# A change to a kernel

A Trainium2 kernel in raw Bass. Each change is traced through the code before it is run; then its result is given, and at the end why.

## The inputs

From the reference program:

~~~python
D_MODEL = 1024
BATCH = 1
SEQ = 1024
DEPTH = 1
DEC_BATCH = 8
DEC_SEQ = 1
PAST_LEN = 256
PAGE_SIZE = 128
N_META = 16
N_HEADS_A = 4
DH_QK = 64
DV_A = 2 * DH_QK
W_A = N_HEADS_A * DV_A
QK_W = N_HEADS_A * 2 * DH_QK
W_C = D_MODEL - W_A
CONV_WIDTH = 3
D_MIX = W_A + W_C
D_PROJ = 2 * QK_W + W_A + 3 * W_C
SPLITS = [QK_W, 2 * QK_W, 2 * QK_W + W_A, 2 * QK_W + W_A + W_C, 2 * QK_W + W_A + 2 * W_C]
N_BUCKETS = 32
MAX_EXACT = N_BUCKETS // 2
MAX_DISTANCE = 128
N_GROUPS = 4
EXPERTS_PER_GROUP = 8
N_EXPERTS = N_GROUPS * EXPERTS_PER_GROUP
TOP_K = 2
D_FF = 256
Q_BLOCK = 128
EPS = 1e-5
NEG_INF = -1e30
ATTN_SCALE = DH_QK ** -0.5
kernel_name = "hymba_diffattn_shortconv_hiermoe_step"
_drawn_inputs = setup_inputs
def setup_inputs(seed: int = 0) -> dict:
    key = jax.random.key(seed)
    ks = jax.random.split(key, 32)
    f32 = jnp.float32
    n_pages = PAST_LEN // PAGE_SIZE
    n_pool = (DEC_BATCH * n_pages * 5) // 4
    nrm = lambda kk, shape, scale=1.0: jax.random.normal(kk, shape, f32) * scale
    gain = lambda kk, shape: 1.0 + 0.02 * jax.random.normal(kk, shape, f32)
    page_table = jax.random.permutation(ks[5], n_pool)[:DEC_BATCH * n_pages]
    page_table = page_table.reshape(DEC_BATCH, n_pages).astype(jnp.int32)
    return {
        "x_prompt": nrm(ks[0], (BATCH, SEQ, D_MODEL)),
        "x_sample": nrm(ks[1], (DEC_BATCH, DEC_SEQ, D_MODEL)),
        "cache_k": nrm(ks[2], (DEPTH, n_pool, PAGE_SIZE, N_HEADS_A, 2, DH_QK)),
        "cache_v": nrm(ks[3], (DEPTH, n_pool, PAGE_SIZE, N_HEADS_A, DV_A)),
        "state_conv": nrm(ks[4], (DEPTH, DEC_BATCH, CONV_WIDTH - 1, W_C)),
        "page_table": page_table,
        "meta_tokens": nrm(ks[6], (N_META, D_MODEL)),
        "rel_bias": nrm(ks[7], (N_BUCKETS, N_HEADS_A), 0.5),
        "w_in": nrm(ks[8], (DEPTH, D_MODEL, D_PROJ), D_MODEL ** -0.5),
        "w_out": nrm(ks[9], (DEPTH, D_MIX, D_MODEL), D_MIX ** -0.5),
        "norm_attn": gain(ks[10], (DEPTH, D_MODEL)),
        "norm_ffn": gain(ks[11], (DEPTH, D_MODEL)),
        "lambda_q1": nrm(ks[12], (DEPTH, DH_QK), 0.1),
        "lambda_k1": nrm(ks[13], (DEPTH, DH_QK), 0.1),
        "lambda_q2": nrm(ks[14], (DEPTH, DH_QK), 0.1),
        "lambda_k2": nrm(ks[15], (DEPTH, DH_QK), 0.1),
        "attn_subln": gain(ks[16], (DEPTH, DV_A)),
        "conv_w": nrm(ks[17], (DEPTH, CONV_WIDTH, W_C), CONV_WIDTH ** -0.5),
        "conv_norm": gain(ks[18], (DEPTH, W_C)),
        "router_group": nrm(ks[19], (DEPTH, D_MODEL, N_GROUPS), D_MODEL ** -0.5),
        "router_expert": nrm(ks[20], (DEPTH, D_MODEL, N_EXPERTS), D_MODEL ** -0.5),
        "w_gate": nrm(ks[21], (DEPTH, N_EXPERTS, D_MODEL, D_FF), D_MODEL ** -0.5),
        "w_up": nrm(ks[22], (DEPTH, N_EXPERTS, D_MODEL, D_FF), D_MODEL ** -0.5),
        "w_down": nrm(ks[23], (DEPTH, N_EXPERTS, D_FF, D_MODEL), D_FF ** -0.5),
        "norm_final": gain(ks[24], (D_MODEL,)),
    }
def setup_inputs(seed=0):
    import zlib
    import numpy as np
    out = dict(_drawn_inputs(seed))
    spreads = {}
    factors = {'attn_subln': 3.165,
     'norm_final': 8.15,
     'norm_ffn': 3.5,
     'lambda_q2': 5.648,
     'conv_norm': 5.926}
    for name, (base, spread) in spreads.items():
        noise = np.random.default_rng([zlib.crc32(name.encode()), seed]).standard_normal(out[name].shape)
        drawn = base * np.exp(spread * noise) if base else spread * noise
        out[name] = __import__('jax').numpy.asarray(drawn.astype(out[name].dtype))
    for name, factor in factors.items():
        out[name] = (out[name] * factor).astype(out[name].dtype)
    return out
~~~

## The kernel

This version passes the check below. Parts that the changes do not touch are left out, as marked.

~~~python
from contextlib import ExitStack
import math
import numpy as np
import concourse.bass as bass
from concourse import mybir
F32 = mybir.dt.float32
F32R = mybir.dt.float32r
I32 = mybir.dt.int32
ALU = mybir.AluOpType
ACT = mybir.ActivationFunctionType
AX = mybir.AxisListType
P = 128
D = 1024
SEQ, META, DEC = 1024, 16, 8
TOK = META + SEQ + DEC
PROMPT = META + SEQ
NT = -(-TOK // P)
# ... lines 18 to 26 left out
NE, NG, EPG = 32, 4, 8
# ... lines 28 to 35 left out
CB = 96
OV = -(-TOK // CB) - 1
XB = 22
MAXB = NE + XB
# ... lines 40 to 48 left out
    cols, at = [], {}
    def put(name, a):
        a = np.broadcast_to(np.asarray(a, np.float32), (P, np.shape(a)[-1]))
        at[name] = (sum(c.shape[1] for c in cols), a.shape[1])
# ... lines 53 to 76 left out
def step_kernel(nc, I, O):
# ... lines 78 to 89 left out
    with ctx:
        cursor = [nc.sbuf_base + (-nc.sbuf_base) % 64]
        def at(name, shape, dt, offset):
            return nc.alloc_sbuf_tensor_at(name, shape, dt, offset=offset)
# ... lines 94 to 98 left out
        def keep(name, shape, dt=F32):
            size = 4 * int(np.prod(shape[1:]))
            return at(name, shape, dt, region(size))
# ... lines 102 to 105 left out
        cst = keep("cst", [P, NCST])
        NFIRST = P + 4 * NT
        def C(name, rows=P):
            a, n = CAT[name]
            return cst[0:rows, a:a + n]
        ssq = keep("ssq", [P, NT])
        rstd = keep("rstd", [P, NT])
        lamw = keep("lamw", [P, 8])
        rel33 = keep("rel33", [NE + 1, H])
        conv_w = keep("conv_w_T", [P, CJ, 3])
        conv_g = keep("conv_g_T", [P, CJ])
        subln = keep("subln", [P, P])
        cssq = keep("cssq", [P, NT])
        crstd = keep("crstd", [P, NT])
        mean_eps = keep("mean_eps", [P, NT])
        stT = keep("stT", [P, CJ, 2 * DEC])
        utail = keep("utail", [P, CJ, 10])
        logits = keep("logits", [P, NT, NG + NE])
        o_keys = region(512)
        s_keys = at("s_keys", [P, PAGES, DEC * H * 2], F32, o_keys)
        pages_sb = keep("pages_sb", [1, DEC * PAGES], I32)
# ... lines 127 to 129 left out
        ust = keep("ust", [P, UB, 20])
        hst = keep("hst", [P, 2, 4])
        gate_w = keep("gate_w", [P, 2, NT])
        addr = keep("addr", [P, 2 * NT], I32)
        slot_tok = keep("slot_tok", [P, MAXB], I32)
        xlist = keep("xlist", [P, XB + 1], I32)
        idx_cur = keep("idx_cur", [P, 4], I32)
        fst = keep("fst", [P, 4, 4])
# ... lines 138 to 144 stand in the diff
        TB = 4 * TOK + 32
        n_hi = at("n_hi", [P, KC, TOK], F32R, r0)
        n_lo = at("n_lo", [P, KC, TOK], F32R, r0 + 33536)
        r_w = r0 + 67072
        r_p = [r0 + 83456, r0 + 96448]
        r_vc = r0 + 109440
        r_kt = r0 + 113664
        r_st = r0 + 118272
        r_sc = r0 + 127488
        r_at = r0 + 144128
        r_on = r0 + 148736
        r_o = r0 + 149760
        r_c = r0 + 166528
        r_cv = r0 + 183296
# ... lines 159 to 172 left out
        o_n = at("o_n", [P, 2, P], F32, r_on)
# ... lines 174 to 206 left out
        pj = [bank(f"pj{i}") for i in range(6)]
# ... lines 208 to 221 left out
            def did(ins):
                ins.then_inc(s, 1)
                n[0] = n[0] + 1
                return n[0]
# ... lines 226 to 238 left out
        s_step = sem("s_step")
# ... lines 240 to 349 left out
        ROW_TILES = [(0, 4), (4, 8), (8, 9)]
# ... lines 351 to 427 left out
        def store_rows(sp, kind, h):
# ... lines 429 to 431 left out
            part = slice(P * h, P * (h + 1))
# ... lines 433 to 435 left out
            sp.dma_start(rows[0:P * (NT - 1), part].rearrange("(i p) c -> p i c", p=P), src[:, 0:NT - 1, :]).then_inc(s, 16)
            sp.dma_start(rows[P * (NT - 1):PROMPT, part], src[0:TAIL, NT - 1, :]).then_inc(s, 16)
            sp.dma_start(samp[:, part], src[TAIL:TAIL + DEC, NT - 1, :]).then_inc(s, 16)
# ... lines 439 to 571 left out
        def low_w(eng, n):
            eng.wait_ge(s_whi, n + 1)
            w = w_slot(n)
            eng.tensor_tensor(w_lo[w][:], w_raw[w][:], w_hi[w][:].bitcast(F32), ALU.subtract).then_inc(s_wlo, 1)
        def dve_low_wo(dve, m):
            hi, lo = (wc_hi, wc_lo) if m < 4 else (wa_hi, wa_lo)
            dve.wait_ge(s_whi, NB + m + 1)
            dve.tensor_tensor(lo[:, m % 4, :], wo_raw[m][:], hi[:, m % 4, :].bitcast(F32), ALU.subtract).then_inc(s_wol, 1)
# ... lines 580 to 590 left out
        def pool_split(pool, i, what):
# ... lines 592 to 596 left out
            pool.tensor_tensor(lo[:, i % 2, :, 0:M], src[:, :, cols(i)], hi[:, i % 2, :, 0:M].bitcast(F32), ALU.subtract).then_inc(s_csl, 1)
        def pool_ad(pool, did):
            pool.memset(c_ssum[:], 0.0).then_inc(s_cadd, 1)
            pool.wait_ge(s_first, 16)
            for i in range(NT):
# ... lines 602 to 605 left out
                pool.tensor_tensor(rstd[0:M, i:i + 1], mean_eps[0:M, i:i + 1], C("mhalf", M)[:, 0:1], ALU.pow).then_inc(s_rstd, 1)
            pool.wait_ge(s_wlo, 3)
            low_w(pool, 3)
            for s in range(SLOTS):
# ... lines 610 to 620 left out
                if s == S_CSUM + 1:
# ... lines 622 to 625 left out
                    pool.tensor_tensor(crstd[:], mean_eps[:], C("mhalf")[:, 0:NT], ALU.pow).then_inc(s_crstd, 1)
                if (i := tile_at(s, L_H)) is not None:
# ... lines 628 to 631 left out
                    pool.tensor_tensor(hst[0:M, i % 2, 2:3], hst[0:M, i % 2, 1:2], C("mhalf", M)[:, 0:1], ALU.pow).then_inc(s_hrstd, 1)
# ... lines 633 to 649 left out
        def act_evac(act, g):
# ... lines 651 to 654 left out
            part = slice(t0, t0 + tn)
            act.wait_ge(s_ch, g + 1)
            if kind == "V":
                act.activation(v_cur[:, part], src, ACT.Copy).then_inc(s_eva, 1)
            elif kind == "K":
                act.activation(kT[h % 2][:, part], src, ACT.Copy).then_inc(s_eva, 1)
            elif kind == "Q":
                act.activation(qT[h % 2][:, part], src, ACT.Copy, scale=DH ** -0.5).then_inc(s_eva, 1)
            else:
                if h >= 1 and c == 0:
                    act.wait_ge(s_cadd, h + 1)
                act.activation(hcv[:, part], src, ACT.Copy).then_inc(s_eva, 1)
# ... lines 667 to 674 left out
        def act_rows(act, kind, h):
# ... lines 676 to 680 left out
            for q, (t0, t1) in enumerate(ROW_TILES):
                M = P if t0 < 8 else LAST
                b = used_bank(act, kind, h, q)
                act.activation(dst[0:M, t0:t1, :], b[0:M, 0:P * (t1 - t0)].rearrange("p (t c) -> p t c", c=P), ACT.Copy).then_inc(s_be, 1)
# ... lines 685 to 699 left out
        def act_ad(act):
# ... lines 701 to 725 left out
            for c in range(3):
                a, b = 512 * c, min(GW, 512 * c + 512)
                act.wait_ge(s_bias, c + 1)
                act.activation(g_sb[:, a:b], pj[2 + c][0:H, 0:b - a], ACT.Copy).then_inc(s_gsb, 1)
# ... lines 730 to 732 left out
            act.activation(lamw[:, 2:4], lamw[:, 0:2], ACT.Exp).then_inc(s_lexp, 1)
            act.wait_ge(s_stT, 1)
            act.activation(stT[:].rearrange("p j s -> p (j s)"), pj[5][:, 0:CJ * 2 * DEC], ACT.Copy).then_inc(s_stT, 1)
# ... lines 736 to 740 left out
            for s in range(SLOTS):
# ... lines 742 to 802 left out
                if (t := unit_at(s, 1)) is not None:
# ... lines 804 to 808 left out
                    act.activation(junk_o[0:M, :], pj[4 + t % 2][0:M, 0:P], ACT.Square, accum_out=ust[0:M, t % UB, 15:16]).then_inc(s_osq, 1)
# ... lines 810 to 874 left out
        def pe_row_group(pe, kind, h, q):
# ... lines 876 to 879 left out
            t0, t1 = ROW_TILES[q]
# ... lines 881 to 884 left out
        def pe_flip(pe, h, q):
            pe.wait_ge(s_strin, 16 * (h + 1))
            b = use_bank(pe, "f", h, q)
            pe.matmul(b[:, 0:384], C("flip"), st_raw[:, 384 * q:384 * (q + 1)], start=True, stop=True).then_inc(s_b, 1)
# ... lines 889 to 946 left out
        def pe_ad(pe):
# ... lines 948 to 958 left out
            for c in range(3):
                a, b = 512 * c, min(GW, 512 * c + 512)
                pe.matmul(pj[2 + c][0:H, 0:b - a], rel33[:], hot_sb[:, a:b], start=True, stop=True).then_inc(s_bias, 1)
# ... lines 962 to 1084 left out
        def dve_conv(dve, did, h):
            def settle():
                dve.wait_ge(s_step, did.n[0])
# ... lines 1088 to 1098 left out
        def dve_combine(dve, did, t):
            def settle():
                dve.wait_ge(s_step, did.n[0])
# ... lines 1102 to 1111 left out
        def dve_scores(dve, did, s):
# ... lines 1113 to 1130 left out
            dve.wait_ge(s_step, did.n[0])
            dve.tensor_scalar(ust[0:M, x, 8:10], ust[0:M, x, 6:8], -1.0, None, ALU.mult).then_inc(s_nmx, 1)
        def dve_on(dve, t):
# ... lines 1134 to 1138 left out
            dve.scalar_tensor_tensor(o_n[0:M, t % 2, :], pj[4 + t % 2][0:M, 0:P], ust[0:M, x, 19:20], subln[0:M, :], ALU.mult, ALU.mult).then_inc(s_on, 1)
        def dve_ad(dve, did):
            did(dve.memset(rel33[NE:NE + 1, :], -BIG))
            did(dve.memset(u_ext[:, 0:2], 0.0))
            dve.wait_ge(s_step, did.n[0])
# ... lines 1144 to 1153 left out
            for i in range(NT):
# ... lines 1155 to 1157 left out
                for b in range(2):
                    dve.wait_ge(s_nhi, 2 * i + b + 1)
                    dve.tensor_tensor(n_lo[:, 4 * b:4 * b + 4, cols(i)], tp[b][:].rearrange("p (c t) -> p c t", c=4)[:, :, 0:M],
                                      n_hi[:, 4 * b:4 * b + 4, cols(i)].bitcast(F32), ALU.subtract).then_inc(s_nlo, 1)
# ... lines 1162 to 1167 left out
            dve.wait_ge(s_step, did.n[0])
# ... lines 1169 to 1173 left out
            dve.scalar_tensor_tensor(lamw[:, 4:5], lamw[:, 3:4], -LAM_INIT, lamw[:, 2:3], ALU.add, ALU.subtract).then_inc(s_lam, 1)
            dve.wait_ge(s_lam, 3)
            dve.wait_ge(s_bias, 3)
            for s in range(SLOTS):
# ... lines 1178 to 1197 left out
                if (i := tile_at(s, L_T)) is not None:
# ... lines 1199 to 1203 left out
                    for b in range(2):
                        part = slice(512 * b, 512 * (b + 1))
                        dve.scalar_tensor_tensor(xr[i % 2][0:M, part], pj[b][0:M, :], crstd[0:M, i:i + 1], xr[i % 2][0:M, part],
                                                 ALU.mult, ALU.add).then_inc(s_t, 1)
                if (i := tile_at(s, L_H)) is not None:
# ... lines 1209 to 1216 left out
                    for b in range(2):
                        part = slice(512 * b, 512 * (b + 1))
                        dve.tensor_tensor(h_sb[0:M, i % 2, part], pj[2 + b][0:M, :], xr[i % 2][0:M, part], ALU.add).then_inc(s_hx, 1)
# ... lines 1220 to 1237 left out
                if (i := tile_at(s, L_LG)) is not None:
                    M = ROWS[i]
                    if i == 0:
                        dve.wait_ge(s_fill, 16 * XB)
                    dve.wait_ge(s_lg, i + 1)
                    dve.tensor_copy(logits[0:M, i, :], pj[4][0:M, 0:NG + NE]).then_inc(s_lge, 1)
# ... lines 1244 to 1288 left out
        def dve_page(dve, did, n):
# ... lines 1290 to 1293 left out
            dve.wait_ge(s_step, did.n[0])
            dve.tensor_reduce(s_keys[:, g, 8 * b:8 * b + 8], prod[:].rearrange("p (g d) -> p g d", d=DH), AX.X, ALU.add).then_inc(s_pair, 1)
            dve.wait_ge(s_pair, n + 1)
        def pe_sample(pe, s):
# ... lines 1298 to 1303 left out
            elif s == S_WEIGHTS:
# ... lines 1305 to 1307 left out
                pe.matmul(smp[0:DEC * H, 256:257], C("pair", NS), p64[:, PAST:PAST + 1], start=True, stop=True).then_inc(s_smp, 1)
# ... lines 1309 to 1316 left out
        def dve_sample(dve, did, s):
            def settle():
                dve.wait_ge(s_step, did.n[0])
# ... lines 1320 to 1352 left out
        def dve_sample_weights(dve, did):
            dve.wait_ge(s_e64, 1)
            did(dve.reciprocal(st64[:, 5:6], st64[:, 4:5]))
            did(dve.scalar_tensor_tensor(st64[:, 6:7], C("odd", NS), lamw[0:NS, 4:5], C("even", NS), ALU.mult, ALU.add))
            dve.wait_ge(s_step, did.n[0])
            did(dve.tensor_tensor(st64[:, 7:8], st64[:, 5:6], st64[:, 6:7], ALU.mult))
            dve.wait_ge(s_step, did.n[0])
# ... lines 1360 to 1363 left out
        def act_sample(act):
            act.wait_ge(s_p64, 1)
            act.activation(p64[:], p64[:], ACT.Exp, bias=st64[:, 3:4], accum_out=st64[:, 4:5]).then_inc(s_e64, 1)
        def pool_sample_root(pool, did):
# ... lines 1368 to 1370 left out
            pool.tensor_tensor(st32[:, 3:4], st32[:, 2:3], C("mhalf", DEC * H)[:, 0:1], ALU.pow).then_inc(s_r32, 1)
        RD = 4
        e_at = [r0 + 83456, r0, r0 + 24576, r0 + 49152]
        e_raw = [at(f"e_raw{r}", [P, 3, 2048], F32, e_at[r]) for r in range(RD)]
        e_lo = [at(f"e_lo{r}", [P, 3, 2048], F32R, e_at[r]) for r in range(RD)]
        e_hig = [at("e_hig0", [P, 2, 2048], F32R, r_o), at("e_hig1", [P, 2, 2048], F32R, r_cv)]
        e_hid = [at("e_hid0", [P, 2048], F32R, r_o + 16384), at("e_hid1", [P, 2048], F32R, r0 + 108032)]
        xg = [at(f"xg{r}", [P, D], F32, r_sc + 4096 * r + 128 * (r // 2)) for r in range(RD)]
        xT_hi = at("xT_hi", [P, 2, KC, CB], F32R, r_o + 24576)
        xT_lo = at("xT_lo", [P, 2, KC, CB], F32R, r0 + 73728)
        yo = at("yo", [P, 2, D], F32, r0 + 116224)
# ... lines 1382 to 1384 left out
        hT_lo = at("hT_lo", [P, 2, CB], F32R, r_at + 3072)
        def e_hi(par, q):
            return e_hig[par][:, q, :] if q < 2 else e_hid[par][:]
        grp = at("grp", [P, 3, NT, NG], F32, r_on)
# ... lines 1389 to 1395 stand in the diff
        lem = at("lem", [P, NT, NE], F32, r_t + 4608)
        eq = at("eq", [P, NT, NE], F32, r_t + 5760)
        slot_f = at("slot_f", [P, NE], F32, r_t + 6912)
        mark = at("mark", [P, NT + 2, NE], F32R, r_w + 6656)
        beforeR = at("beforeR", [P, P], F32R, r_w + 8064)
        onesR = at("onesR", [P, P], F32R, r_w + 8576)
# ... lines 1402 to 1412 stand in the diff
        S_EARLY = S_D + 2 * (NT - 1) + 3
        s_rx = sem("s_rx")
        s_re = sem("s_re")
        s_mark = sem("s_mark")
        s_rank = sem("s_rank")
        s_ph = sem("s_ph")
        TE = NT - 2
        rank_ps = pj[5][:, 0:(NT + 1) * NE].rearrange("p (t e) -> p t e", e=NE)
        s_pm = sem("s_pm")
        s_slots = sem("s_slots")
        def spread(ap, dims):
            return bass.AP(tensor=ap.tensor, offset=ap.offset, ap=[list(ap.ap[0])] + dims)
        def both(ap, dims):
            return spread(ap, [[0, 2]] + dims)
        def each(ap, n, inner):
            return spread(ap, [[1, n], [0, inner]])
        def over_rows(ap, outer, n):
            return spread(ap, [[0, outer], [1, n]])
        def route_top2(dve, did, t0, t1):
            def do(ins):
                did(ins)
                dve.wait_ge(s_step, did.n[0])
            T = t1 - t0
            dve.wait_ge(s_lge, t1)
            g, e = logits[:, t0:t1, 0:NG], logits[:, t0:t1, NG:NG + NE]
            code = C("code")
            def first_max(vals, n, m, v, tmp):
                do(dve.tensor_reduce(m, vals, AX.X, ALU.max))
                do(dve.tensor_tensor(tmp, vals, each(m, T, n), ALU.is_equal))
                do(dve.tensor_tensor(tmp, tmp, over_rows(code, T, n), ALU.mult))
                do(dve.tensor_reduce(v, tmp, AX.X, ALU.max))
# ... lines 1444 to 1447 left out
            first_max(g, NG, gs[:, 0, t0:t1], gs[:, 1, t0:t1], grp[:, 0, t0:t1])
            dve.tensor_tensor(grp[:, 1, t0:t1], g, each(gs[:, 0, t0:t1], T, NG), ALU.subtract).then_inc(s_rx, 1)
            do(dve.tensor_tensor(eq[:, t0:t1], over_rows(C("codeg"), T, NE), each(gs[:, 1, t0:t1], T, NE), ALU.not_equal))
            do(dve.scalar_tensor_tensor(lem[:, t0:t1], eq[:, t0:t1], -BIG, e, ALU.mult, ALU.add))
            for c in range(2):
                first_max(lem[:, t0:t1], NE, ms[:, c, t0:t1], ev[:, c, t0:t1], eq[:, t0:t1])
                do(dve.tensor_tensor(hot2[:, c, t0:t1], over_rows(code, T, NE), each(ev[:, c, t0:t1], T, NE), ALU.is_equal))
                if c == 0:
                    do(dve.scalar_tensor_tensor(lem[:, t0:t1], hot2[:, 0, t0:t1], -3.0 * BIG, lem[:, t0:t1], ALU.mult, ALU.add))
            if t1 == NT:
                do(dve.tensor_tensor(eq[:, t0:t1], hot2[:, 0, t0:t1], hot2[:, 1, t0:t1], ALU.add))
                dve.tensor_tensor(mark[:, 1 + t0:1 + t1, :], eq[:, t0:t1], each(C("valid")[:, t0:t1], T, NE), ALU.mult).then_inc(s_mark, 1)
            else:
                dve.tensor_tensor(mark[:, 1 + t0:1 + t1, :], hot2[:, 0, t0:t1], hot2[:, 1, t0:t1], ALU.add).then_inc(s_mark, 1)
            dve.tensor_tensor(gs[:, 2, t0:t1], ms[:, 1, t0:t1], ms[:, 0, t0:t1], ALU.subtract).then_inc(s_rx, 1)
            tokens(dve, did, t0, t1)
        def tokens(dve, did, t0, t1):
            T = t1 - t0
            dve.wait_ge(s_step, did.n[0])
            for c in range(2):
                did(dve.tensor_tensor(block_tok[:, c, t0:t1], hot2[:, c, t0:t1], each(C("token1")[:, t0:t1], T, NE), ALU.mult))
        def route_rank(dve, did, t0, t1):
            T = t1 - t0
            dve.wait_ge(s_rank, 1 if t0 == 0 else 2)
# ... lines 1472 to 1483 stand in the diff
                dve.wait_ge(s_step, did.n[0])
# ... lines 1485 to 1491 stand in the diff
            do(dve.tensor_copy(slot_tok[0:CB, 0:NE], slot_f[0:CB, :]))
            dve.sem_inc(s_slots, 1)
        def route_more(dve, did, n):
            def do(ins):
# ... lines 1496 to 1511 stand in the diff
                do(dve.tensor_reduce(rk[:, 1, c], big_x[:], AX.X, ALU.add))
            elif n == 4:
                for c in range(2):
# ... lines 1515 to 1529 stand in the diff
                    if j >= 2:
# ... lines 1531 to 1537 stand in the diff
                    part = slice(XB // 2 * b, XB // 2 * (b + 1))
                    do(dve.tensor_tensor(xl[:], each(C("iota128")[:, part], XB // 2, NE), over_rows(upto, XB // 2, NE), ALU.is_ge))
                    do(dve.tensor_reduce(xlf[:, part], xl[:], AX.X, ALU.add))
            elif n == 11:
                do(dve.tensor_scalar(xlf[:, 0:XB], xlf[:, 0:XB], float(NE - 1), None, ALU.min))
                do(dve.tensor_copy(xlf[:, XB:XB + 1], nxs[:, 1, 2 * NE - 1:2 * NE]))
# ... lines 1544 to 1573 stand in the diff
            out = pj[5][:, 0:(NT + 1) * NE]
            pe.matmul(out, onesR[:], mark[:, 0:NT + 1, :].rearrange("p t e -> p (t e)"), start=True, stop=False)
            for t in range(TE):
                pe.matmul(out[:, NE * (t + 2):], onesR[:], spread(mark[:, t + 1, :], [[0, NT - 1 - t], [1, NE]]),
                          start=False, stop=False, skip_group_check=True)
            pe.matmul(out, beforeR[:], mark[:, 1:NT + 2, :].rearrange("p t e -> p (t e)"), start=False, stop=True).then_inc(s_rank, 1)
        def pe_r(pe):
            pe.wait_ge(s_t, 2 * NT)
            for c in range(2):
                pe.wait_ge(s_ph, c + 1)
                for t in range(TE):
                    pe.matmul(pj[1][0:CB, 0:NE], place_hot[:, c, t, :], block_tok[:, c, t, :], start=(c + t == 0), stop=False)
            pe.wait_ge(s_mark, 3)
            out = pj[5][:, 0:(NT + 1) * NE]
            for t in range(TE, NT):
                pe.matmul(out[:, NE * (t + 1):], onesR[:], spread(mark[:, t + 1, :], [[0, NT - t], [1, NE]]),
# ... lines 1590 to 1592 left out
            for c in range(2):
                pe.wait_ge(s_ph, 2 + c + 1)
                for t in range(TE, NT):
                    ins = pe.matmul(pj[1][0:CB, 0:NE], place_hot[:, c, t, :], block_tok[:, c, t, :], start=False, stop=(c == 1 and t == NT - 1))
            ins.then_inc(s_pm, 1)
        def pe_more(pe, n):
            for j in (n - 7, n - 6):
# ... lines 1600 to 1606 stand in the diff
        s_lo = [sem(f"s_lo{q}") for q in range(3)]
        s_idx = sem("s_idx")
        s_xg = [sem(f"s_xg{i}") for i in range(RD)]
        s_xt = sem("s_xt")
        s_xthi = sem("s_xthi")
# ... lines 1612 to 1625 left out
        gu_bank, ht_bank, dn = [pj[0], pj[1]], pj[3], [pj[4], pj[5]]
        y_rows = y_dram.rearrange("(p b) c -> p b c", b=MAXB)
        def after(n, k):
            return not isinstance(n, int) or n >= k
        def turn(n):
            return n // RD + 1 if isinstance(n, int) else n - NE + NE // RD + 1
        def yturn(n):
            return n // 2 if isinstance(n, int) else n - NE + NE // 2
        def load_piece(sp, n, q, r, m, expert):
            if not isinstance(n, int):
                sp.wait_ge(s_dn, n)
            elif n >= RD:
                sp.wait_ge(s_dn if q == 2 else s_gu, n - RD + 1)
            w = I[("w_gate", "w_up", "w_down")[q]][0]
            if q < 2:
                src = w[bass.ds(expert, 1)].rearrange("a (p k) f -> p (a k f)", p=P)
                dst = e_raw[r][:, q, :]
            else:
                src = w[bass.ds(expert, 1)].rearrange("a (f p) c -> p (a f) c", p=P)
                dst = e_raw[r][:, q, :].rearrange("p (f c) -> p f c", f=2)
# ... lines 1646 to 1650 left out
        def high(act, n, q, r, par):
            act.wait_ge(s_er[3 * r + q], 16 * turn(n))
            if after(n, 2):
                act.wait_ge(s_dn if q == 2 else s_gu, n - 1)
            act.activation(e_hi(par, q), e_raw[r][:, q, :], ACT.Copy).then_inc(s_hi[q], 1)
# ... lines 1656 to 1667 stand in the diff
            pool.indirect_dma_start(xg[r][0:CB, :], None, hn_dram, bass.IndirectOffsetOnAxis(ap=slot_tok[0:CB, n:n + 1], axis=0),
                                    bounds_check=TOK - 1, oob_is_err=False).then_inc(s_xg[r], 16)
        def gather_more(pool, n, r):
            pool.wait_ge(s_xt, 2 * n)
            pool.tensor_copy(idx_cur[0:CB, r:r + 1], slot_tok[0:CB, bass.ds(n, 1)]).then_inc(s_idx, 1)
# ... lines 1673 to 1676 left out
        def pe_xt(pe, n, r):
            pe.wait_ge(s_xg[r], 16 * turn(n))
            rows = xg[r][0:CB, :].rearrange("s (p k) -> s k p", k=KC)
            for q in range(2):
                if after(n, 1):
                    pe.wait_ge(s_xtlo, 2 * n + q - 1)
                for c in range(4):
                    ins = pe.transpose(xb[q][:, CB * c:CB * (c + 1)], rows[:, 4 * q + c, :], C("ident")[0:CB, 0:CB])
# ... lines 1685 to 1691 left out
        def dve_xt(dve, n, par):
            for q in range(2):
                dve.wait_ge(s_xthi, 2 * n + q + 1)
                dve.tensor_tensor(xT_lo[:, par, 4 * q:4 * q + 4, :].rearrange("p c t -> p (c t)"), xb[q][:, 0:4 * CB],
                                  xT_hi[:, par, 4 * q:4 * q + 4, :].rearrange("p c t -> p (c t)").bitcast(F32), ALU.subtract).then_inc(s_xtlo, 1)
        def pe_gu(pe, n, r, par, k0, k1):
            if k0 == 0:
                pe.wait_ge(s_xtlo, 2 * n + 2)
                pe.wait_ge(s_lo[0], n + 1)
                pe.wait_ge(s_lo[1], n + 1)
                if after(n, 2):
                    pe.wait_ge(s_hh, n - 1)
            for k in range(k0, k1):
                for a, (x, w) in enumerate(((xT_hi, e_hig[par]), (xT_hi, e_lo[r]), (xT_lo, e_hig[par]))):
# ... lines 1706 to 1731 left out
        def dve_ht(dve, n):
            dve.wait_ge(s_hthi, n + 1)
            dve.tensor_tensor(hT_lo[:].rearrange("p f t -> p (f t)"), ht_bank[:, 0:2 * CB], hT_hi[:].rearrange("p f t -> p (f t)").bitcast(F32),
                              ALU.subtract).then_inc(s_htlo, 1)
        def pe_dn(pe, n, r, par):
            pe.wait_ge(s_htlo, n + 1)
            pe.wait_ge(s_lo[2], n + 1)
# ... lines 1739 to 1747 left out
        def y_half(eng, n, par, b):
# ... lines 1749 to 1751 left out
            part = slice(512 * b, 512 * (b + 1))
            if b == 0:
                eng.activation(yo[0:CB, par, part], dn[b][0:CB, :], ACT.Copy).then_inc(s_y0, 1)
            else:
                eng.tensor_copy(yo[0:CB, par, part], dn[b][0:CB, :]).then_inc(s_y1, 1)
        def more_blocks(eng, body):
            eng.wait_ge(s_slots, 2)
            extra = eng.value_load(xlist[0:1, XB:XB + 1], min_val=0, max_val=XB)
            with eng.Fori(0, XB) as x:
                with eng.If(x < extra):
                    body(NE + x, RD - 1, 1, x)
        def sp_m(sp):
# ... lines 1764 to 1770 left out
            for n in range(NE):
                if n + RD < NE:
                    for q in (1, 0):
                        load_piece(sp, n + RD, q, n % RD, n // RD + 1, n + RD)
                if n >= 1 and n + RD - 1 < NE:
                    load_piece(sp, n + RD - 1, 2, (n - 1) % RD, (n - 1) // RD + 1, n + RD - 1)
# ... lines 1777 to 1788 left out
        def pool_m(pool, did):
            pool.wait_ge(s_slots, 1)
            for w in range(2):
                pool.wait_ge(s_hst[w], 16 * (5 - w))
                pool.wait_ge(s_hnst[w], 16 * (5 - w))
            for n in range(3):
                gather(pool, n, n)
# ... lines 1796 to 1810 stand in the diff
                    store_block(act, n - 2, n % 2)
                if 0 <= n - 1 < NE:
                    act_ht(act, n - 1)
                if 2 <= n < NE:
                    high(act, n, 2, n % RD, n % 2)
                if 0 <= n < NE:
                    act_silu(act, n, n % 2)
                if 2 <= n + 2 < NE:
                    high(act, n + 2, 1, (n + 2) % RD, n % 2)
# ... lines 1820 to 1834 left out
        def dve_m(dve, did):
            for n in range(-2, NE + 1):
                if n == -2:
                    route_more(dve, did, 0)
                    route_more(dve, did, 1)
                    low(dve, 0, 1, 0, 0)
                    low(dve, 0, 0, 0, 0)
                if 1 <= n + 1 < NE:
                    low(dve, n + 1, 1, (n + 1) % RD, (n + 1) % 2)
                if 0 <= n - 1:
                    dve_ht(dve, n - 1)
                if 1 <= n + 1 < NE:
# ... lines 1847 to 1854 stand in the diff
                    dve_xt(dve, n + 2, n % 2)
            def body(n, r, par, x):
                low(dve, n, 1, r, par)
                low(dve, n, 0, r, par)
# ... lines 1859 to 1863 left out
        def pe_m(pe):
            for n in range(-2, NE + 1):
                if 0 <= n < NE:
                    pe_gu(pe, n, n % RD, n % 2, 0, KC // 2)
                if 0 <= n - 1:
                    pe_ht(pe, n - 1)
                if 0 <= n < NE:
                    pe_gu(pe, n, n % RD, n % 2, KC // 2, KC)
                if 0 <= n - 1:
# ... lines 1873 to 1880 stand in the diff
                pe_ht(pe, n)
                pe_dn(pe, n, r, par)
            more_blocks(pe, body)
        RF = 4
        f_h = [at(f"f_h{i}", [P, D], F32, r0 + 4096 * i if i < 6 else r0 + 83456 + 4096 * (i - 6)) for i in range(NT)]
        g_fin = at("g_fin", [P, D], F32, r0 + 83456 + 12288)
        f_y = at("f_y", [P, RF, 2, D], F32, r0 + 24576)
        f_o = at("f_o", [P, RF, D], F32, r0 + 57344)
        f_junk = at("f_junk", [P, D], F32, r0 + 83456 + 16384)
# ... lines 1890 to 1901 left out
        def sp_f(sp):
            def out(i):
# ... lines 1904 to 1908 left out
                elif i < NT - 1:
# ... lines 1910 to 1920 left out
        def pool_f(pool, did):
            pool.wait_ge(s_ally, 1)
            def root(i):
# ... lines 1924 to 1927 left out
                pool.tensor_tensor(fst[0:M, i % RF, 2:3], fst[0:M, i % RF, 1:2], C("mhalf", M)[:, 0:1], ALU.pow).then_inc(s_fr, 1)
# ... lines 1929 to 1939 left out
        def act_f(act):
            act.wait_ge(s_ally, 1)
            for i in range(NT):
                M = ROWS[i]
                act.wait_ge(s_fs, 2 * i + 2)
                if i >= 1:
# ... lines 1946 to 1951 stand in the diff
                M, r = ROWS[i], i % RF
                dve.wait_ge(s_fr, i + 1)
                dve.scalar_tensor_tensor(f_o[0:M, r, :], f_o[0:M, r, :], fst[0:M, r, 2:3], g_fin[0:M, :], ALU.mult, ALU.mult).then_inc(s_fn, 1)
            for i in range(NT):
# ... lines 1956 to 1960 left out
                for c in range(2):
                    dve.scalar_tensor_tensor(f_o[0:M, r, :], f_y[0:M, r, c, :], gate_w[0:M, c, i:i + 1], (f_h[i][0:M, :], f_o[0:M, r, :])[c],
# ... lines 1963 to 2005 left out
    ins = {k: nc.dram_tensor(f"in_{k}", arrays[f"in_{k}"].shape, mybir.dt.from_np(arrays[f"in_{k}"].dtype), kind="ExternalInput").ap()
           for k in inputs}
# ... lines 2008 to 2011 left out
~~~

## The check

Each version is built for the chip and then run in the instruction-level simulator with its race detector on. The run must end, and the outputs must be finite and agree with the reference within bounds. A version can fail by a data race, a semaphore race, a deadlock, NaN or inf, wrong values, a read of memory that it has not written, or a refusal by the build. The simulator fills memory that was never written with NaN and refuses most reads of bytes that still belong to an earlier tile. The race detector takes semaphore waits and drains, with what follows from them, as order. Queue order serves between TensorE's matmuls and transposes, except in the row-tile case below; on another engine it does not order a compute instruction's write after an earlier compute instruction's read, whatever the distance. It also counts as data races, when nothing orders them, two engines on one PSUM bank and 32-partition quadrant, reads included; two matmuls from different row tiles of one tiling mode into one bank and quadrant; and two Pool instructions in which different Q7 cores both read or both write the same 16 partitions, the cores being counted from each operand's start partition. A wait on an engine's compute instruction covers its earlier compute instructions. Most reads of SBUF or PSUM bytes last written under another tensor's name are refused, padding included.

## Change 1, to the kernel above

~~~diff
--- before.py
+++ after.py
@@ -138,7 +138,8 @@
         o_junk = region(512)
         junk_o = at("junk_o", [P, P], F32, o_junk)
         hot2 = keep("hot2", [P, 2, NT, NE])
-        rk = keep("rk", [P, 7, 2, NT])
+        rk0 = keep("rk0", [P, 2, NT])
+        rks = keep("rks", [P, 3, 2, NT])
         gs = keep("gs", [P, 6, NT])
         r0 = region(200192)
         STR = P * NT
@@ -1389,7 +1390,6 @@
         ms = at("ms", [P, 2, NT], F32, r_on + 448)
         ev = at("ev", [P, 2, NT], F32, r_on + 544)
         xlf = at("xlf", [P, XB + 1], F32, r_on + 640)
-        cnt = at("cnt", [P, NE], F32, r_on + 736)
         r_t = r_o + 24576
         big2 = at("big2", [P, 2, NT, NE], F32, r_t)
         block_tok = at("block_tok", [P, 2, NT, NE], F32R, r_t + 2304)
@@ -1402,11 +1402,18 @@
         place_hot = at("place_hot", [P, 2, NT, CB], F32R, r_st)
         over_e = at("over_e", [P, NE, OV], F32, r0 + 81472)
         xl = at("xl", [P, XB // 2, NE], F32, r0 + 81472)
-        nxs = at("nxs", [P, 2, 2 * NE], F32, o_junk)
         big_x = at("big_x", [P, NT, NE], F32, r0 + 79872)
         tok_x = at("tok_x", [P, 2, NT, XB], F32R, r0 + 79872)
         over2 = at("over2", [P, 2, NT, OV], F32, r0 + 181504)
-        hot_x = at("hot_x", [P, NT, XB], F32, r0 + 181504)
+        NR = 7 * 2 * NT
+        rk = pj[2][:, 0:NR].rearrange("p (i c t) -> p i c t", i=7, c=2)
+        cnt = pj[2][:, NR:NR + NE]
+        nx_ps = pj[2][:, NR + NE:NR + 3 * NE]
+        nxs = at("nxs", [P, 2, 2 * NE], F32, o_junk)
+        hot_x = pj[2][:, NR + 3 * NE:NR + 3 * NE + NT * XB].rearrange("p (t x) -> p t x", x=XB)
+        x_col = NR + 3 * NE + NT * XB
+        assert x_col + XB <= 512
+        list_x = pj[2][0:CB, x_col:x_col + XB]
         place_x = at("place_x", [P, 2, 3, CB], F32R, r0 + 124416)
         slot_x = at("slot_x", [P, XB], F32, o_keys)
         S_CONST = S_SCORES + 2
@@ -1472,12 +1479,12 @@
             for c in range(2):
                 did(dve.tensor_tensor(big2[:, c, t0:t1], rank_ps[:, t0:t1, :], hot2[:, c, t0:t1], ALU.mult))
             dve.wait_ge(s_step, did.n[0])
-            did(dve.tensor_reduce(rk[:, 0, :, t0:t1], big2[:, :, t0:t1], AX.X, ALU.add))
+            did(dve.tensor_reduce(rk0[:, :, t0:t1], big2[:, :, t0:t1], AX.X, ALU.add))
         def route_place(dve, did, t0, t1):
             T = t1 - t0
             dve.wait_ge(s_step, did.n[0])
             for c in range(2):
-                dve.tensor_tensor(place_hot[:, c, t0:t1], over_rows(C("iota128"), T, CB), each(rk[:, 0, c, t0:t1], T, CB), ALU.is_equal).then_inc(s_ph, 1)
+                dve.tensor_tensor(place_hot[:, c, t0:t1], over_rows(C("iota128"), T, CB), each(rk0[:, c, t0:t1], T, CB), ALU.is_equal).then_inc(s_ph, 1)
         def dve_r(dve, did):
             def do(ins):
                 did(ins)
@@ -1485,7 +1492,7 @@
             route_top2(dve, did, TE, NT)
             route_rank(dve, did, TE, NT)
             route_place(dve, did, TE, NT)
-            do(dve.tensor_copy(cnt[:], rank_ps[:, NT, :]))
+            do(dve.tensor_copy(cnt, rank_ps[:, NT, :]))
             dve.wait_ge(s_pm, 1)
             do(dve.tensor_scalar(slot_f[0:CB, :], pj[1][0:CB, 0:NE], 0.0, 4096.0, ALU.is_equal, ALU.mult))
             do(dve.scalar_tensor_tensor(slot_f[0:CB, :], pj[1][0:CB, 0:NE], -1.0, slot_f[0:CB, :], ALU.add, ALU.add))
@@ -1496,16 +1503,19 @@
                 did(ins)
                 dve.wait_ge(s_step, did.n[0])
             nx = [nxs[:, i, NE:2 * NE] for i in range(2)]
-            upto, below = nxs[:, 1, NE:2 * NE], nxs[:, 1, NE - 1:2 * NE - 1]
+            upto, below = nx_ps[:, NE:2 * NE], nx_ps[:, NE - 1:2 * NE - 1]
             flat = [rk[:, i].rearrange("p a b -> p (a b)") for i in range(7)]
+            sb = [rks[:, i].rearrange("p a b -> p (a b)") for i in range(3)]
             evf = ev[:].rearrange("p a b -> p (a b)")
             if n == 0:
                 did(dve.memset(nxs[:, :, 0:NE], 0.0))
-                do(dve.tensor_tensor(over_e[:], spread(cnt[:], [[1, NE], [0, OV]]), over_rows(C("over"), NE, OV), ALU.is_gt))
+                did(dve.tensor_copy(rk[:, 0], rk0[:]))
+                do(dve.tensor_tensor(over_e[:], spread(cnt, [[1, NE], [0, OV]]), over_rows(C("over"), NE, OV), ALU.is_gt))
                 do(dve.tensor_reduce(nx[0], over_e[:], AX.X, ALU.add))
             elif n == 1:
                 for i, d in enumerate((1, 2, 4, 8, 16)):
                     do(dve.tensor_tensor(nx[(i + 1) % 2], nx[i % 2], nxs[:, i % 2, NE - d:2 * NE - d], ALU.add))
+                did(dve.tensor_copy(nx_ps, nxs[:, 1, :]))
             elif n in (2, 3):
                 c = n - 2
                 do(dve.tensor_tensor(big_x[:], hot2[:, c], over_rows(below, NT, NE), ALU.mult))
@@ -1515,15 +1525,16 @@
                     did(dve.tensor_tensor(over2[:, c], each(rk[:, 0, c], NT, OV), over_rows(C("over"), NT, OV), ALU.is_ge))
                 dve.wait_ge(s_step, did.n[0])
                 do(dve.tensor_reduce(rk[:, 2], over2[:], AX.X, ALU.add))
-                do(dve.scalar_tensor_tensor(flat[3], flat[2], -float(CB), flat[0], ALU.mult, ALU.add))
+                do(dve.tensor_copy(sb[0], flat[2]))
+                do(dve.scalar_tensor_tensor(flat[3], sb[0], -float(CB), flat[0], ALU.mult, ALU.add))
                 do(dve.scalar_tensor_tensor(flat[4], flat[1], float(NE - 1) - CODE, evf, ALU.add, ALU.add))
-                do(dve.tensor_tensor(flat[4], flat[4], flat[2], ALU.add))
+                do(dve.tensor_tensor(sb[1], flat[4], sb[0], ALU.add))
             elif n == 5:
-                do(dve.scalar_tensor_tensor(flat[4], flat[2], 1.0, flat[4], ALU.min, ALU.mult))
+                do(dve.scalar_tensor_tensor(flat[4], flat[2], 1.0, sb[1], ALU.min, ALU.mult))
                 do(dve.scalar_tensor_tensor(flat[5], flat[4], CODE, evf, ALU.add, ALU.subtract))
                 for c in range(2):
-                    do(dve.tensor_tensor(hot_x[:], over_rows(C("iota128")[:, NE:MAXB], NT, XB), each(rk[:, 5, c], NT, XB), ALU.is_equal))
-                    do(dve.tensor_tensor(tok_x[:, c], hot_x[:], each(C("token1"), NT, XB), ALU.mult))
+                    do(dve.tensor_tensor(hot_x, over_rows(C("iota128")[:, NE:MAXB], NT, XB), each(rk[:, 5, c], NT, XB), ALU.is_equal))
+                    do(dve.tensor_tensor(tok_x[:, c], hot_x, each(C("token1"), NT, XB), ALU.mult))
             elif n in (6, 8, 10):
                 for j in (n - 6, n - 5):
                     c, t0 = j // 3, 3 * (j % 3)
@@ -1531,7 +1542,8 @@
                         dve.wait_ge(s_pm, j)
                     dve.tensor_tensor(place_x[:, j % 2], over_rows(C("iota128"), 3, CB), each(rk[:, 3, c, t0:t0 + 3], 3, CB), ALU.is_equal).then_inc(s_ph, 1)
             elif n == 7:
-                do(dve.scalar_tensor_tensor(flat[6], flat[3], float(MAXB), flat[5], ALU.mult, ALU.add))
+                do(dve.tensor_copy(sb[2], flat[5]))
+                do(dve.scalar_tensor_tensor(flat[6], flat[3], float(MAXB), sb[2], ALU.mult, ALU.add))
                 did(dve.tensor_copy(addr[:], flat[6]))
             elif n == 9:
                 for b in range(2):
@@ -1544,30 +1556,35 @@
                 did(dve.tensor_copy(xlist[:], xlf[:]))
             elif n == 12:
                 dve.wait_ge(s_pm, 7)
-                do(dve.tensor_scalar(slot_x[0:CB, :], pj[2][0:CB, 0:XB], 0.0, 4096.0, ALU.is_equal, ALU.mult))
-                do(dve.scalar_tensor_tensor(slot_x[0:CB, :], pj[2][0:CB, 0:XB], -1.0, slot_x[0:CB, :], ALU.add, ALU.add))
+                do(dve.tensor_scalar(slot_x[0:CB, :], list_x, 0.0, 4096.0, ALU.is_equal, ALU.mult))
+                do(dve.scalar_tensor_tensor(slot_x[0:CB, :], list_x, -1.0, slot_x[0:CB, :], ALU.add, ALU.add))
                 did(dve.tensor_copy(slot_tok[0:CB, NE:MAXB], slot_x[0:CB, :]))
-            elif n == 13:
-                dve.wait_ge(s_re, 4)
-                do(dve.tensor_reduce(gs[:, 3, :], grp[:, 2], AX.X, ALU.add))
-                do(dve.tensor_scalar(gs[:, 5, :], gs[:, 4, :], 1.0, None, ALU.add))
-                do(dve.tensor_tensor(gs[:, 3, :], gs[:, 3, :], gs[:, 5, :], ALU.mult))
-                do(dve.reciprocal(gate_w[:, 0, :], gs[:, 3, :]))
-                do(dve.tensor_tensor(gate_w[:, 1, :], gate_w[:, 0, :], gs[:, 4, :], ALU.mult))
+                dve.wait_ge(s_step, did.n[0])
                 dve.sem_inc(s_slots, 1)
+        def gates(dve, did):
+            def do(ins):
+                did(ins)
+                dve.wait_ge(s_step, did.n[0])
+            dve.wait_ge(s_re, 4)
+            do(dve.tensor_reduce(gs[:, 3, :], grp[:, 2], AX.X, ALU.add))
+            do(dve.tensor_scalar(gs[:, 5, :], gs[:, 4, :], 1.0, None, ALU.add))
+            do(dve.tensor_tensor(gs[:, 3, :], gs[:, 3, :], gs[:, 5, :], ALU.mult))
+            do(dve.reciprocal(gate_w[:, 0, :], gs[:, 3, :]))
+            do(dve.tensor_tensor(gate_w[:, 1, :], gate_w[:, 0, :], gs[:, 4, :], ALU.mult))
         def act_route_consts(act):
             act.wait_ge(s_wol, 8)
             act.activation(beforeR[:], C("before"), ACT.Copy).then_inc(s_re, 1)
             act.activation(onesR[:], C("ones"), ACT.Copy).then_inc(s_re, 1)
+        def act_gates(act):
+            act.wait_ge(s_rx, 6)
+            act.activation(grp[:, 2], grp[:, 1], ACT.Exp).then_inc(s_re, 1)
+            act.activation(gs[:, 4, :], gs[:, 2, :], ACT.Exp).then_inc(s_re, 1)
         def act_r(act):
+            act_gates(act)
             act.wait_ge(s_hx, 2 * NT)
             act.wait_ge(s_dm, 2 * NT)
             for q in (1, 0, 2):
                 high(act, 1, q, 1, 1)
-        def act_gates(act):
-            act.wait_ge(s_rx, 6)
-            act.activation(grp[:, 2], grp[:, 1], ACT.Exp).then_inc(s_re, 1)
-            act.activation(gs[:, 4, :], gs[:, 2, :], ACT.Exp).then_inc(s_re, 1)
         def pe_rank_early(pe):
             pe.wait_ge(s_mark, 2)
             pe.wait_ge(s_re, 2)
@@ -1600,7 +1617,7 @@
                 c, t0 = j // 3, 3 * (j % 3)
                 pe.wait_ge(s_ph, 4 + j + 1)
                 for t in range(3):
-                    ins = pe.matmul(pj[2][0:CB, 0:XB], place_x[:, j % 2, t, :], tok_x[:, c, t0 + t, :], start=(j + t == 0), stop=(j + t == 7))
+                    ins = pe.matmul(list_x, place_x[:, j % 2, t, :], tok_x[:, c, t0 + t, :], start=(j + t == 0), stop=(j + t == 7))
                 ins.then_inc(s_pm, 1)
         s_er = [sem(f"s_er{i}") for i in range(3 * RD)]
         s_hi = [sem(f"s_hi{q}") for q in range(3)]
@@ -1656,12 +1673,6 @@
         def low(eng, n, q, r, par):
             eng.wait_ge(s_hi[q], n + 1)
             eng.tensor_tensor(e_lo[r][:, q, :], e_raw[r][:, q, :], e_hi(par, q).bitcast(F32), ALU.subtract).then_inc(s_lo[q], 1)
-        def low_quarters(pool, n, r, par):
-            pool.wait_ge(s_hi[2], n + 1)
-            for j in range(4):
-                part = slice(512 * j, 512 * (j + 1))
-                ins = pool.tensor_tensor(e_lo[r][:, 2, part], e_raw[r][:, 2, part], e_hi(par, 2)[:, part].bitcast(F32), ALU.subtract)
-            ins.then_inc(s_lo[2], 1)
         def gather(pool, n, r):
             if n >= RD:
                 pool.wait_ge(s_xt, 2 * (n - RD) + 2)
@@ -1796,15 +1807,13 @@
             for n in range(NE):
                 if n + 3 < NE:
                     gather(pool, n + 3, (n + 3) % RD)
-                low_quarters(pool, n, n % RD, n % 2)
+                low(pool, n, 2, n % RD, n % 2)
             def body(n, r, par, x):
                 gather_more(pool, n, r)
-                low_quarters(pool, n, r, par)
+                low(pool, n, 2, r, par)
             more_blocks(pool, body)
         def act_m(act):
             for n in range(-2, NE + 2):
-                if n == 1:
-                    act_gates(act)
                 if 2 <= n + 1 < NE:
                     high(act, n + 1, 0, (n + 1) % RD, (n + 1) % 2)
                 if 0 <= n - 2:
@@ -1847,8 +1856,8 @@
                     low(dve, n + 1, 0, (n + 1) % RD, (n + 1) % 2)
                 if 0 <= n < NE:
                     dve_mult(dve, n, n % 2)
-                if n >= 2:
-                    route_more(dve, did, n)
+                if n >= 3:
+                    route_more(dve, did, n - 1)
                 if 0 <= n - 1:
                     y_half(dve, n - 1, (n - 1) % 2, 1)
                 if n + 2 < NE:
@@ -1873,8 +1882,8 @@
                     pe_dn(pe, n - 1, (n - 1) % RD, (n - 1) % 2)
                 if n + 2 < NE:
                     pe_xt(pe, n + 2, (n + 2) % RD)
-                if n in (7, 9, 11):
-                    pe_more(pe, n)
+                if n - 1 in (7, 9, 11):
+                    pe_more(pe, n - 1)
             def body(n, r, par, x):
                 pe_xt(pe, n, r)
                 pe_gu(pe, n, r, par, 0, KC)
@@ -1946,6 +1955,7 @@
                     act.wait_ge(s_fq, i)
                 act.activation(f_junk[0:M, :], f_o[0:M, i % RF, :], ACT.Square, accum_out=fst[0:M, i % RF, 0:1]).then_inc(s_fq, 1)
         def dve_f(dve, did):
+            gates(dve, did)
             dve.wait_ge(s_ally, 1)
             dve.wait_ge(s_dconst, 64)
             def norm(i):
~~~

### Trace

1. The diff in order.
   - `rk` leaves SBUF; `rk0` and `rks` (three rows) are kept in SBUF.
   - `cnt` leaves `r_on+736`.
   - `rk`, `cnt`, `nx_ps`, `hot_x` and `list_x` become column ranges of PSUM bank `pj[2]`.
   - `route_rank` and `route_place` use `rk0`.
   - `dve_r` writes `cnt` in PSUM.
   - `route_more` 0, 1, 4, 5 and 7 gain copies; `upto` and `below` read `nx_ps`.
   - Stage 12 reads `list_x` and increments `s_slots`. Stage 13 becomes `gates`, called in `dve_f`.
   - `act_gates` moves from `act_m` to the head of `act_r`.
   - `pe_more` accumulates into `list_x`.
   - `low_quarters` gives way to `low`, one Pool instruction.
   - DVE runs `route_more(n-1)` for n >= 3; PE runs `pe_more(n-1)` when n-1 is 7, 9 or 11.

2. Column sum in `pj[2]`. NT = 9 (TOK 1048), so NR = 126. `cnt` ends at 158, `nx_ps` at 222, and `hot_x` (9*22 = 198) at 420. `list_x` ends at 442. This fits in 512, and the assert holds.

3. Is any DVE instruction given two PSUM tensor inputs? The Trainium skill's PSUM page says the second would read as zeros.
   - Stage 0 compares `cnt` with a constant in SBUF. The copy `rk[:, 0]` from `rk0` has one input.
   - Stages 2 and 3 multiply `hot2` (SBUF) by `below` (PSUM).
   - Stage 4: `flat[3]` takes `sb[0]` and `flat[0]`; `flat[4]` takes `flat[1]` and `evf`; `sb[1]` takes `flat[4]` and `sb[0]`.
   - Stage 5: `flat[2]` with `sb[1]`; `flat[4]` with `evf`; iota with `rk[:,5]`; `hot_x` with a constant.
   - Stage 7: `flat[3]` with `sb[2]`.
   Each has one PSUM input, and all PSUM writes are fp32. The operand rule is kept.

4. Are the new names written before they are read? `rk0` is written by `route_rank`. `rk[:,0]` is written in stage 0, row 1 in stages 2 and 3, and rows 2 to 6 in their own stages. `nx_ps` is filled from all of `nxs[:, 1, :]`, whose low half was set to zero in stage 0 and whose high half holds the last of five scan steps (i = 4 writes index 1). `cnt` is written in `dve_r`. That covers these four.

5. The copy into `nx_ps` ends stage 1 with `did` and no wait. Stage 2 reads it in DVE loop 3. Between them DVE has put out `low` increments of `s_lo`, on which `pe_gu` waits, and `dve_mult` depends on the gate and up products of that block. A wait on a later DVE instruction covers the earlier copy. The wait lines in `dve_mult` are left out, but no fault is visible here.

6. Does `start=True` on `list_x` destroy `rk` data? The first matmul (j = 0, t = 0) clears only the written-bits of the bank's quadrants, not the data. DVE values in other columns survive, and only `list_x` columns are accumulated by PE. The values are kept; simultaneous access is the separate question.

7. With `pj[2]` now holding both DVE working data and the PE accumulation, which DVE accesses can meet `pe_more`? First trip, `pe_more(7)`, j = 0 and 1.
   PE loop n = 8: `pe_gu(8)` first half, `pe_ht(7)`, `pe_gu(8)` second half, `pe_dn(7)`, `pe_xt(10)`, `pe_more(7)`.
   DVE loop n = 8: `low(9, 1)`, `dve_ht(7)`, `low(9, 0)`, `dve_mult(8)`, `route_more(7)`, `y_half(7)`, `dve_xt(10)`.

8. Suspicion one: stage 6 itself. DVE writes `place_x` for j = 0, increments `s_ph`, then reads `rk[:, 3]` for j = 1. Could PE write the bank meanwhile? Stage 6 runs in DVE loop 7. PE reaches `pe_more(7)` only after `pe_dn(7)`, which has `pe.wait_ge(s_htlo, n + 1)`, that is 8. The eighth increment comes from `dve_ht(7)` in DVE loop 8, after all of stage 6. That wait orders the pair.

9. Suspicion two: stage 7. It does `dve.tensor_copy(sb[2], flat[5])`, then reads `flat[3]`, writes `flat[6]`, and reads `flat[6]` for `addr`. All are in `pj[2]` on 128 partitions. PE writes `list_x` in `pj[2][0:CB]`, quadrants 0 to 2.
   - Does DVE wait for `pe_more(7)`? Stage 7 has no wait on `s_pm`. Earlier in that DVE loop, `dve_mult(8)` can depend on `pe_gu(8)`, the activation after it and `pe_ht(7)`, and the PE work among these comes before `pe_more(7)` in PE order.
   - Does PE wait for stage 7? The `pe_more` waits are `s_ph` 5 and 6, both reached in stage 6. `pe_dn(7)` needs `s_htlo` 8, set before stage 7. `pe_xt(10)` needs `s_xtlo` up to 2*10+1-1 = 20, supplied by `dve_xt(9)` in DVE loop 7, and a gather of block 10. `y_half(7)` follows stage 7 and needs `pe_dn(7)`, so PE's own `pe_dn(7)` cannot need it.
   No path joins the two in either direction. They share one bank and quadrants, on two engines.

10. Could hidden lines of `pe_dn` or `dve_mult` close it? An ordering would need PE to wait on stage 7's last instruction or on DVE work after it, and the only such later work in that loop is `y_half(7)` and `dve_xt(10)`, which depend on `pe_dn(7)` and `pe_xt(10)` themselves. In the other direction DVE would need a semaphore fired by or after `pe_more(7)`. That is `s_pm`, or a semaphore that PE fires in loop 9 or later. Likely no such wait is among them.

11. Stage 8, DVE loop 9: its waits on `s_pm` 2 and 3, and `dve_mult(9)` after `pe_gu(9)`, put it behind `pe_more(7)`. Stage 9, DVE loop 10: `over_rows(upto, ...)` reads `nx_ps` in `pj[2]` while PE loop 10 runs `pe_more(9)`. The same shape appears again, also with no `s_pm` wait. Stage 11 reads `nxs` in SBUF. Stage 12 waits for `s_pm` 7, which is all six groups plus the one from `pe_r`.

12. Deadlock check. Stage 10 needs `s_pm` 4 and 5, given by `pe_more(9)` in PE loop 10 before DVE loop 11. Stage 12 needs 7, given in PE loop 12 before DVE loop 13. `s_slots` reaches 2 in stage 12, before `more_blocks`. `act_gates` needs `s_rx` 6, two from each of three `route_top2` calls; the last is in `dve_r`, and the printed part of that call waits only on `s_lge` and its own steps. No cycle appears.

13. The rest. `gates` waits for `s_re` 4 and runs before the first use of `gate_w` in `dve_f`; `grp` at `r_on` is clear of the final-phase tiles. Pool's single `low` has the same operands and one increment. Neither adds a fault.

14. Forecast: operands, values and progress look sound. The failure expected first is a PSUM bank conflict between DVE stage 7 on `rk` and the PE matmuls of `pe_more(7)` into `list_x`, both in `pj[2]`. It is unordered on every schedule, and stage 9 against `pe_more(9)` repeats it.

Verdict before the run: it fails with a data race (chance of passing: 4 in 100).

### Result

The version failed with a data race.

~~~text
PsumBankConflict: PSUM bank conflict (core 0): PE WRITE(pj2) and the earlier DVE READ(pj2) both use PSUM bank 2, partitions 0-31, and nothing orders them: the earlier instruction is DVE instruction #831 and engine PE is only synchronized with DVE instructions through #826.
Prior Instruction I-5467 : DVE TensorCopy wait:S[s_step]>=256 out=[dt.int32@addr_69_set:[[18, 128], [1, 18]]] in=[dt.float32@pj2_set+108:[[512, 128], [1, 18]]]  update:S[s_step]++1
Current Instruction I-10312 :  PE Matmult wait:S[s_ph]>=5 out=[dt.float32@pj2_set+420:[[512, 96], [1, 22]]] in=[dt.float32r@tok_x_200_set:[[396, 128], [1, 22]], dt.float32r@place_x_203_set:[[576, 128], [1, 96]]] start_tensor_calc=True stop_tensor_calc=False tile_size=(128, 128) tile_position=(0, 0) 
~~~

## Trying a fix

Step 9: DVE #831 is stage 7's `addr` copy, reading `flat[6]` (+108); `pe_more(7)` writes `list_x` (+420), synchronized only through #826. Step 11 adds stage 9. DVE must leave `pj[2]` before the group opens: stage late operands in `rks` and `nxs`, avoiding mid-group accesses.

~~~diff
--- before.py
+++ after.py
@@ -1504,5 +1504,5 @@
                 dve.wait_ge(s_step, did.n[0])
             nx = [nxs[:, i, NE:2 * NE] for i in range(2)]
-            upto, below = nx_ps[:, NE:2 * NE], nx_ps[:, NE - 1:2 * NE - 1]
+            upto, below = nxs[:, 1, NE:2 * NE], nx_ps[:, NE - 1:2 * NE - 1]
             flat = [rk[:, i].rearrange("p a b -> p (a b)") for i in range(7)]
             sb = [rks[:, i].rearrange("p a b -> p (a b)") for i in range(3)]
@@ -1533,4 +1533,6 @@
                 do(dve.scalar_tensor_tensor(flat[4], flat[2], 1.0, sb[1], ALU.min, ALU.mult))
                 do(dve.scalar_tensor_tensor(flat[5], flat[4], CODE, evf, ALU.add, ALU.subtract))
+                do(dve.tensor_copy(sb[0], flat[3]))
+                do(dve.tensor_copy(sb[2], flat[5]))
                 for c in range(2):
                     do(dve.tensor_tensor(hot_x, over_rows(C("iota128")[:, NE:MAXB], NT, XB), each(rk[:, 5, c], NT, XB), ALU.is_equal))
@@ -1541,9 +1543,8 @@
                     if j >= 2:
                         dve.wait_ge(s_pm, j)
-                    dve.tensor_tensor(place_x[:, j % 2], over_rows(C("iota128"), 3, CB), each(rk[:, 3, c, t0:t0 + 3], 3, CB), ALU.is_equal).then_inc(s_ph, 1)
+                    dve.tensor_tensor(place_x[:, j % 2], over_rows(C("iota128"), 3, CB), each(rks[:, 0, c, t0:t0 + 3], 3, CB), ALU.is_equal).then_inc(s_ph, 1)
             elif n == 7:
-                do(dve.tensor_copy(sb[2], flat[5]))
-                do(dve.scalar_tensor_tensor(flat[6], flat[3], float(MAXB), sb[2], ALU.mult, ALU.add))
-                did(dve.tensor_copy(addr[:], flat[6]))
+                do(dve.scalar_tensor_tensor(sb[1], sb[0], float(MAXB), sb[2], ALU.mult, ALU.add))
+                did(dve.tensor_copy(addr[:], sb[1]))
             elif n == 9:
                 for b in range(2):
~~~

After stage 5, DVE touches `pj[2]` only in stage 12, behind `s_pm` 7; `pe_more(7)` waits for `s_ph` 5 from stage 6, after stage 5. The reused `rks` rows are dead by then, each write is waited for by `do`, and `nxs` stays unchanged. No SBUF space or semaphore count changes. The remaining risk is a later hidden fault, such as `gates` in `dve_f` or stage 12, which the failed run had not reached. Chance of passing: 85 in 100.

The patched version passed the check.

The run confirms that the patch as a whole passes; the patched version was not run on a chip, and no run tested a hunk alone. It cures the fault for stages 7 and 9, giving up some PSUM operands: `flat[6]` is now unused. "DVE must leave `pj[2]`" is too strong: waits on `s_pm` could order those stages. "No SBUF space or semaphore count changes" holds for the space, but `s_step` gains one increment: stage 5 adds two and stage 7 drops one. That DVE touches `pj[2]` after stage 5 only in stage 12 rests in part on left-out lines, such as the body of `dve_mult` and the definition of `xb`.

## Why change 1 failed

The rule comes from the message and from the Trainium skill's PSUM page: two engines may not use one bank and quadrant unordered, whatever the columns. In the kernel before the change, `rk` was an SBUF tensor.

A chip can be harmed when the accesses overlap: the page gives `PSUM_COLLISION`, status 1004 and wrong data for colliding reads, here the values copied into `addr`. Whether they overlap in time on a chip was not run.

The trace in hindsight. Step 9 decided it. One line of step 1 is false: `route_more` 5 gains no copy in change 1. The diff only changes its operands to `sb[1]` and `hot_x`, and the copies are in stages 0, 1, 4 and 7. In step 3, "Each has one PSUM input" is false of the stage 0 copy, whose only input `rk0` is in SBUF; the operand rule is still kept. The forecast rests on neither line.

Steps 5, 9, 10 and 11 lean on unprinted waits of `dve_mult`. In step 11 the printed wait on `s_pm` 2 covers only j = 0 before the j = 2 read, so that read rests on the waits of `dve_ht(8)` and `dve_mult(9)` earlier in that DVE loop. The result settles steps 9 and 10.

The second fault, `upto` in stage 9 against `pe_more(9)`, was not reported by the failing run. The patched version lacks it, since `upto` is read from `nxs`. The reads that step 11 orders in stage 8 are gone from the bank too: `place_x` is made from `rks`.

To carry over. When scratch tensors move from SBUF into a PSUM bank that PE also writes, pair every DVE or ACT access of that bank, whatever its columns, with each matmul that writes a 32-partition quadrant it uses, and find the semaphore waits or drains that order the two. A wait that guards a matmul operand covers the accesses before that operand's write, not the later ones.
